# A change to a kernel

A Trainium2 kernel in raw Bass. Each change is traced through the code before it is run; then its result is given, and at the end why.

## The inputs

From the reference program:

~~~python
D_MODEL = 1024
BATCH = 1
SEQ = 256
DEPTH = 1
CTX_LEN = 256
GRID_W = 64
POOL_WINDOWS = (2, 4, 8, 16)
POOL_GROUPS = len(POOL_WINDOWS)
POOL_GROUP_DIM = 128
POOL_WIDTH = POOL_GROUPS * POOL_GROUP_DIM
GLA_HEADS = 4
GLA_DK = D_MODEL // 2
GLA_DV = D_MODEL
GLA_HK = GLA_DK // GLA_HEADS
GLA_HV = GLA_DV // GLA_HEADS
GLA_GATE_RANK = 16
GLA_GATE_NORMALIZER = 16.0
GLA_CHUNK = 64
N_BRANCHES = 2
IN_WIDTHS = (POOL_WIDTH, GLA_DK, GLA_DK, GLA_DV, GLA_DV, N_BRANCHES * D_MODEL, 2 * GLA_GATE_RANK)
IN_SPLITS = tuple(int(s) for s in np.cumsum(IN_WIDTHS)[:-1])
D_IN = int(sum(IN_WIDTHS))
N_GROUPS = 4
EXPERTS_PER_GROUP = 8
N_EXPERTS = N_GROUPS * EXPERTS_PER_GROUP
TOP_K_IN_GROUP = 2
D_EXPERT = D_MODEL // 2
MOD_CHUNKS = 6
EPS = 1e-6
DEPTH_2 = 2
HEAD_DIM = 64
N_MIXERS = 2
MOBA_HEADS = 16
MOBA_BLOCK = 256
MOBA_TOPK = 3
MOBA_Q_CHUNK = 32
DIL_GROUPS = ((128, 1), (512, 4), (2048, 16))
DIL_HEADS_PER_GROUP = 4
DIL_HEADS = DIL_HEADS_PER_GROUP * len(DIL_GROUPS)
def setup_inputs(seed=0):
    out = dict(first_inputs(seed))
    for name, value in second_inputs(seed + 1).items():
        if name != "x":
            out[name + "_2"] = value
    return out
def setup_inputs(seed=0):
    import zlib
    import numpy as np
    out = dict(_drawn_inputs(seed))
    spreads = {}
    factors = {'c_ctx': 3.33,
     'norm1_g': 3.456,
     'gla_a2_f': 3.613,
     'gla_a2_b': 3.747,
     'gla_onorm_g': 6.762,
     'pool_scale': 3.187,
     'router_grp_b': 64.0,
     'router_exp_b': 64.0,
     'norm2_g': 8.0}
    for name, (base, spread) in spreads.items():
        noise = np.random.default_rng([zlib.crc32(name.encode()), seed]).standard_normal(out[name].shape)
        drawn = base * np.exp(spread * noise) if base else spread * noise
        out[name] = jnp.asarray(drawn.astype(out[name].dtype))
    for name, factor in factors.items():
        out[name] = (out[name] * factor).astype(out[name].dtype)
    return out
~~~

## The kernel

This version passes the check below. Parts that the changes do not touch are left out, as marked.

~~~python
import numpy as np
import concourse.bass as bass
from concourse import mybir
from contextlib import ExitStack
P = 128
D = 1024
KT = D // P
T = 256
TT = T // P
CH = 64
NCH = T // CH
NH = 4
HV = 256
DK = NH * P
RANK = 16
POOLG = 4
WINDOWS = (2, 4, 8, 16)
NE, NG, EG = 32, 4, 8
# ... lines 19 to 26 left out
GATE_NORM = 16.0
# ... lines 28 to 30 left out
SC_W = 384
def constants():
    s, t = np.arange(P)[:, None], np.arange(P)[None, :]
    chunk = (s // CH) == (t // CH)
    inv = 1.0 / GATE_NORM
    parts = {
# ... lines 37 to 51 stand in the diff
    parts["sin"] = np.tile(np.sin(ang).astype(np.float32).T, (4, 1))
    parts["slot"] = np.broadcast_to(t % SLOTS + 1, (P, P))
# ... lines 54 to 59 stand in the diff
        at[name] = (n, a.shape[1])
        cols.append(a)
        n += a.shape[1]
    return at, np.ascontiguousarray(np.concatenate(cols, 1), np.float32)
def score_masks():
    out = []
    for span, dil in ((T, 1),) + tuple((w // d, d) for w, d in DIL):
        q, k = np.arange(T)[:, None], np.arange(T)[None, :]
# ... lines 68 to 72 left out
CONST_AT, _ = constants()
# ... lines 74 to 86 left out
EXPERTS_PER_TURN = 4
# ... lines 88 to 97 left out
def slab_plan():
    order = [("mod", 0), ("mod", 2), ("w_in", 2), ("mod", 1), ("mod", 3), ("w_in", 3), ("mod", 4), ("mod", 5), ("w_in", 1), ("mod", 6), ("w_in", 4), ("mod", 7), ("w_in", 0)]
# ... lines 100 to 110 left out
def bank_plan():
    order = [("vectors", 0, "V")]
# ... lines 113 to 120 left out
    order += [("mod_rows", 5, "A"), ("v", 2, "A"), ("v", 3, "A"), ("mod_bc", 5, "V"), ("qT", 0, "V"), ("qT", 1, "V")]
    order += [("mod_rows", 6, "A"), ("v", 4, "A"), ("v", 5, "A"), ("mod_bc", 6, "V"), ("mod_rows", 7, "A"), ("v", 6, "A"), ("v", 7, "A")]
    order += [("mod_bc", 7, "V"), ("mod_rows", 8, "A")]
    for h in range(NH + 1):
        if h < NH:
            order += [("s0", h, "A"), ("sT", (h, 0), "V"), ("sT", (h, 1), "V")]
        if h == 0:
            order += [("mod_bc", 8, "V")]
        else:
            order += [("o", h - 1, "A")] + [("mod_bc", h + 7, "V")] * (h > 1) + [("mod_rows", h + 8, "A")] * (h < NH)
# ... lines 131 to 141 stand in the diff
    for l in range(2):
        order += [("xT", (2 * l + 1, i), "V") for i in range(4)]
        order += [(f"ff{l}", (i, j), "V") for i in range(FF // 256) for j in range(2)]
        if l == 0:
            order += [("xT", (2, i), "V") for i in range(4)]
    return order
SLAB_AT = slab_plan()
_ORDER = bank_plan()
SLABS = list(SLAB_AT)
RING, AHEAD = 4, 10
# ... lines 152 to 156 left out
PARTS = {8: 2}
# ... lines 158 to 198 left out
BANK_AT = {(name, i): n for n, (name, i, _) in enumerate(_ORDER)}
OWNER = [o for _, _, o in _ORDER]
def build(nc, a, out):
# ... lines 202 to 206 left out
    AX = mybir.AxisListType
    ctx = ExitStack()
    with ctx:
# ... lines 210 to 213 left out
        NC = sum(w for _, w in CONST_AT.values())
        const = sb("const", [P, NC])
# ... lines 216 to 218 left out
        ident, ones = C("ident"), C("ones")
        K1 = 1024
        ARENA = 45 * K1 + 9 * SC_W
# ... lines 222 to 225 left out
        def at(o, *dims):
            n = int(np.prod(dims))
            assert o + n <= ARENA
            names = " ".join(f"x{i}" for i in range(len(dims)))
            v = arena[:, o:o + n] if o + n <= LOW else above[:, o - LOW:o - LOW + n]
            if len(dims) == 1:
                return v
            return v.rearrange(f"p ({names}) -> p {names}", **{f"x{i}": d for i, d in enumerate(dims)})
# ... lines 234 to 237 left out
        hT = at(18 * K1, KT, T)
# ... lines 239 to 249 left out
        y1 = at(27 * K1, POOLG, T)
# ... lines 251 to 260 left out
        utok = at(24 * K1, TT, DK)
        pooled = at(25 * K1, POOLG, T)
        osq = at(27 * K1 + 512, HV)
        mod_row = at(44 * K1, 2, 512)
        ez = [at(o * K1, 4, DK) for o in (40, 34)]
# ... lines 266 to 272 stand in the diff
        tmp = at(36 * K1, TT, D)
        h2tok = at(38 * K1, TT, D)
        ttok = at(20 * K1, TT, D)
        o_ = 36 * K1
        pick = at(o_, TT, EXPERTS_PER_TURN * SLOTS)
# ... lines 278 to 289 left out
        def split_at(name, o, *dims):
            t = nc.alloc_sbuf_tensor_at(name, [P, int(np.prod(dims))], F32R, offset=arena_at + 4 * o)
            names = " ".join(f"x{i}" for i in range(len(dims)))
            return t[:, :].rearrange(f"p ({names}) -> p {names}", **{f"x{i}": d for i, d in enumerate(dims)})
        xboth = split_at("xboth", 16 * K1, 2, KT, T)
        xlo, xhi = xboth[:, 0, :, :], xboth[:, 1, :, :]
        whi = split_at("whi", 24 * K1, WB, SLAB // 2)
        wlo = split_at("wlo", 28 * K1, WB, SLAB // 2)
        w3hi = split_at("w3hi", 36 * K1, SLAB // 2)
# ... lines 299 to 305 stand in the diff
        attlo = split_at("attlo", 32 * K1, KT, T)
        pT = [at(22 * K1, GROUP, SC_W), at(32 * K1, GROUP, SC_W)]
        by_cos = at(22 * K1 + GROUP * SC_W, 2, T)
        by_sin = at(35 * K1 + 512, 2, T)
# ... lines 310 to 336 left out
        zlo = split_at("zlo", 20 * K1, KT, T)
        w_pool = at(45 * K1, POOLG, P)
        w_lr = at(45 * K1 + 512, KT, 2 * RANK)
        w_rt = at(45 * K1 + 768, KT, NG + NE)
# ... lines 341 to 346 stand in the diff
        scale1 = sb("scale1", [P, 2, KT])
        lsum = sb("lsum", [P, TT, 2])
        nmean = sb("nmean", [P, TT])
        lss = sb("lss", [P, TT])
        lstd = sb("lstd", [P, TT])
        lrstd = sb("lrstd", [P, TT])
# ... lines 353 to 374 left out
        ring = ctx.enter_context(nc.psum_tensor("ring", [P, RB, 512], F32))
# ... lines 376 to 379 left out
        router_in = sem("router_weights_in")
# ... lines 381 to 386 left out
        landed = [sem(f"slab_landed{i}") for i in range(AHEAD)]
        used = sem("slab_used")
        bank_full = sem("bank_full")
        freed = {"V": sem("bank_freed_by_vector"), "A": sem("bank_freed_by_scalar")}
# ... lines 391 to 400 left out
        d_turned = sem("dense_tokens_turned")
        d_hT = sem("dense_tokens_ready")
        d_full = sem("dense_bank_full")
        d_act = sem("dense_scalar_done")
# ... lines 405 to 411 stand in the diff
        def freed_by(g):
            return freed[OWNER[g]], sum(o == OWNER[g] for o in OWNER[:g + 1])
        def moved(eng, name, i):
            eng.wait_ge(*freed_by(BANK_AT[name, i]))
        m0 = BANK_AT["moe", (0, "x", 0)]
# ... lines 417 to 422 left out
        def turn_moved(eng, it, kind, j, back=0):
# ... lines 424 to 427 left out
            eng.wait_ge(freed[o], it * per + before)
# ... lines 429 to 441 left out
        def half_of(h):
# ... lines 443 to 460 left out
            hi, lo = (t[:, 0:k * w].rearrange("p (k n) -> p k n", k=k) for t in pair)
# ... lines 462 to 507 left out
        def slab_freed(n):
            name, s = SLABS[n]
            if name == "moe":
                e, j = divmod(s, 3)
                turn, e = divmod(e, EXPERTS_PER_TURN)
# ... lines 513 to 548 left out
        def _(sp):
# ... lines 550 to 572 left out
            sp.dma_start(const[:, 0:P + 2], a["consts"][:, 0:P + 2]).then_inc(ident_in, 16)
# ... lines 574 to 577 left out
            def spread(dst, row, landing):
                sp.dma_start(dst, row.unsqueeze(0).to_broadcast([P, D])).then_inc(landing, 16)
            for (name, s), n in SLAB_AT.items():
                if (name, s) == ("w_in", 3):
                    sp.dma_start(const[:, P + 2:], a["consts"][:, P + 2:]).then_inc(consts_in, 16)
                if (name, s) == ("mod", 4):
                    sp.wait_ge(G["h_ready"], KT)
# ... lines 585 to 588 left out
                if (name, s) == ("w_in", 0):
                    sp.dma_start(w_rt[:, :, 0:NG], a["router_grp_w"][0].rearrange("(k p) n -> p k n", p=P)).then_inc(router_in, 16)
                    sp.dma_start(w_rt[:, :, NG:], a["router_exp_w"][0].rearrange("(k p) n -> p k n", p=P)).then_inc(router_in, 16)
                    sp.dma_start(rb[0:NG, :], a["router_grp_b"].rearrange("o n -> n o")).then_inc(router_in, 16)
                    sp.dma_start(rb[NG:NG + NE, :], a["router_exp_b"].rearrange("o n -> n o")).then_inc(router_in, 16)
                if (name, s) == ("w_in", 9):
                    load_expert(moe0, 0, 0)
                    spread(bc_n2, a["norm2_g"][0], bc2_in)
                    sp.dma_start(xres, a["x"][0].rearrange("(a p) n -> p a n", p=P)).then_inc(x_again, 16)
# ... lines 598 to 604 stand in the diff
                    sp.wait_ge(*slab_freed(BEFORE[n]))
                    sp.dma_start(v[:, 0:4, :], src[:, 0:4, :]).then_inc(mod_half_in, 16)
                    sp.dma_start(v[:, 4:, :], src[:, 4:, :]).then_inc(landed[SLOT_OF[n]], 16)
                elif name != "moe":
                    load(n, slab_source(name, s))
                    for l in range(2):
                        if n == SLAB_AT[f"qkv{l}", 0] + RING:
                            if l:
                                sp.wait_ge(G["ht_ready"], 4 * 4)
# ... lines 614 to 616 left out
                elif 2 <= s < looped or s >= looped + per * (TURNS - 2):
# ... lines 618 to 621 left out
                    elif SLOT_OF[n] == 5:
                        sp.wait_ge(G["z_ready"], 4)
                    elif SLOT_OF[n] == 9:
                        sp.wait_ge(G["ht_ready"], 4)
                        sp.wait_ge(bank_full, BANK_AT["router", 1] + 1)
                    elif SLOT_OF[n] == 8:
                        sp.wait_ge(used, OPENED)
                        sp.wait_ge(G["ttok_ready"], 2)
# ... lines 630 to 632 left out
                elif s == looped:
# ... lines 634 to 640 left out
                    sp.wait_ge(G["flag_ready"], 1)
# ... lines 642 to 653 left out
            for i in range(4):
                tt, q = divmod(i, 2)
                sp.wait_ge(G["ht_ready"], 4 * 5 + i + 1)
                f = slice(512 * q, 512 * q + 512)
                sp.dma_start(out[0][tt * P:(tt + 1) * P, f], hres[:, tt, f]).then_inc(G["out_stored"], 16)
            sp.wait_ge(G["out_stored"], 16 * 4)
        @block.scalar
        def _(act):
            n_step = [0]
            def link(ins):
                n_step[0] += 1
                ins.then_inc(a_step, 1)
                act.wait_ge(a_step, n_step[0])
            def take(name, i):
                act.wait_ge(bank_full, BANK_AT[name, i] + 1)
                return bank_of(name, i)
# ... lines 670 to 685 left out
            def split_hi(h):
# ... lines 687 to 693 left out
                raw, hi, _ = half_of(h)
# ... lines 695 to 699 left out
            def pre_hi(i):
                raw, hi, _ = pre_half(i)
# ... lines 702 to 817 left out
            def low_parts(name, i):
                c = pair_step(name, i)
                for j in range(2):
# ... lines 821 to 825 left out
                    elif j == 0 and c >= 14:
                        act.wait_ge(G["mixed"], c - 13)
                    act.activation(lows[:, c % 2, j, :], b[:, 0:T], ACT.Copy).then_inc(G["mlow_ready"], 1)
            def gated(name, i, dst, func):
                moved(act, name, (i, 1))
                act.activation(dst[:, 2 * i:2 * i + 2, :], lows[:, pair_step(name, i) % 2, :, :], func).then_inc(G["gated"], 1)
# ... lines 832 to 837 left out
            for i in range(8):
# ... lines 839 to 841 left out
                if i == 1:
                    moved(act, "oT", 3)
                    act.activation(ghi, gT, ACT.Copy).then_inc(G["ghi_ready"], 1)
                if i == 2:
                    moved(act, "y1", 1)
                    act.activation(yhi, y1, ACT.Copy).then_inc(G["yhi_ready"], 1)
# ... lines 848 to 851 left out
            for i in range(4):
                low_parts("ygla", i)
                split_hi(14 + i + WB)
                act.wait_ge(G["z_ready"], i + 1)
                v = slice(2 * i, 2 * i + 2)
                act.activation(zhi[:, v, :], sq[:, v, :], ACT.Copy).then_inc(G["zhi_ready"], 1)
            for h in range(18 + WB, MIXER_HALVES):
                split_hi(h)
            def token_std(n, tt, src, dst, eps, bias=0.0):
                act.activation(dst, src, ACT.Square, bias=bias, accum_out=lss[:, tt:tt + 1]).then_inc(G["ssq_ready"], 1)
                act.wait_ge(G["ssq_ready"], TT * n + tt + 1)
                act.activation(lstd[:, tt:tt + 1], lss[:, tt:tt + 1], ACT.Sqrt, bias=oeps[:, eps:eps + 1], scale=1.0 / D).then_inc(G["lstd_ready"], 1)
# ... lines 864 to 868 left out
            def residual_square(tt, q, n):
                f = slice(512 * q, 512 * q + 512)
                act.wait_ge(G["x1_ready"], n)
                if n > 2:
                    act.wait_ge(G["ssq_half"], n - 2)
                act.activation(at(44 * K1 + 512 * tt, 512), xres[:, tt, f], ACT.Square, accum_out=lsum[:, tt, q:q + 1]).then_inc(G["ssq_half"], 1)
            def residual_std(tt):
                act.wait_ge(G["ssq_half"], tt + 3)
                act.activation(lss[:, tt:tt + 1], lsum[:, tt, 0:1], ACT.Identity, bias=lsum[:, tt, 1:2]).then_inc(G["ssq_ready"], 1)
                act.wait_ge(G["ssq_ready"], tt + 1)
                act.activation(lstd[:, tt:tt + 1], lss[:, tt:tt + 1], ACT.Sqrt, bias=oeps[:, 0:1], scale=1.0 / D).then_inc(G["lstd_ready"], 1)
            def h_turned(i):
# ... lines 881 to 889 stand in the diff
            residual_square(0, 0, 1)
# ... lines 891 to 907 stand in the diff
            act.activation(drop, m2, ACT.Exp).then_inc(G["rexp_ready"], 1)
            moved(act, "mod_bc", 11)
            act.wait_ge(G["ttok_ready"], 2)
            for g in range(4):
                p_ = slice(32 * g, 32 * g + 32)
                act.activation(gain[p_, :], bc_g2[p_, D // 4 * g:D // 4 * (g + 1)], ACT.Copy).then_inc(G["gain_ready"], 1)
            def expert_turn(it):
                def out_of(kind, j, dst, b):
                    act.wait_ge(bank_full, turn_full(it, kind, j))
                    act.activation(dst, b, ACT.Copy).then_inc(freed["A"], 1)
                out_of("x", 0, xs[:, 0:4, :, :], turn_bank("x", 0).rearrange("p (k j s) -> p k j s", k=4, j=EXPERTS_PER_TURN))
                for j in range(EXPERTS_PER_TURN):
                    act.wait_ge(bank_full, turn_full(it, "up", j))
                    act.activation(s1, turn_bank("up", j)[:, 0:P], ACT.Silu).then_inc(G["s1_ready"], 1)
# ... lines 922 to 925 left out
            act.wait_ge(G["flag_ready"], 1)
            with act.If(act.value_load(flag[0:1, 0:1]) > 0):
                for i in range(4):
# ... lines 929 to 931 left out
                    act.activation(hT[:, 4 * q:4 * q + 4, tt * P:(tt + 1) * P], b, ACT.Copy).then_inc(d_hT, 1)
# ... lines 933 to 940 left out
            def x_high(n, i):
                tt, q = divmod(i, 2)
                b = take("xT", (n, i)).rearrange("p (k t) -> p k t", k=4)
                act.activation(xhi[:, 4 * q:4 * q + 4, tt * P:(tt + 1) * P], b, ACT.Copy).then_inc(G["xhi_ready"], 1)
            def layer_std(n, tt):
                act.wait_ge(G["centred_sum"], TT * (n - 1) + tt + 1)
                token_std(n + 1, tt, rsum_[:, tt, :], squared[1 - n % 2], 1, bias=nmean[:, tt:tt + 1])
            square_roots()
            for tt in range(TT):
                act.wait_ge(G["put_done"], 8 * NE)
# ... lines 951 to 1076 left out
        def _(dve):
            n_step = [0]
            def link(ins):
                n_step[0] += 1
                ins.then_inc(v_step, 1)
                dve.wait_ge(v_step, n_step[0])
            def take(name, i):
                dve.wait_ge(bank_full, BANK_AT[name, i] + 1)
                return bank_of(name, i)
            def step(ins):
                ins.then_inc(v_step, 1)
                n_step[0] += 1
            def split_lo(h):
                if h >= len(HALVES):
                    return
                raw, hi, lo = half_of(h)
# ... lines 1093 to 1095 left out
                    dve.tensor_tensor(in_half(lo, 1), of_half(raw, 1), in_half(hi.bitcast(F32), 1), ALU.subtract).then_inc(G["split_ready"], 1)
                else:
                    dve.tensor_tensor(lo, raw, hi.bitcast(F32), ALU.subtract).then_inc(G["split_ready"], 1)
            def pre_lo(i):
                raw, hi, lo = pre_half(i)
                dve.wait_ge(G["prehi_ready"], i + 1)
                dve.tensor_tensor(lo, raw, hi.bitcast(F32), ALU.subtract).then_inc(G["prelo_ready"], 1)
# ... lines 1103 to 1112 left out
            dve.tensor_copy(cols[:, :], b[:, 0:NVEC]).then_inc(freed["V"], 1)
# ... lines 1114 to 1119 left out
            def mod_bc(s):
# ... lines 1121 to 1124 left out
                dve.tensor_tensor(dst, b, dst, ALU.add).then_inc(freed["V"], 1)
# ... lines 1126 to 1130 left out
                    dve.tensor_scalar(src[:, tt, :], src[:, tt, :], nstd[:, TT * n + tt:TT * n + tt + 1], None, ALU.mult).then_inc(G["tn_ready"], 1)
# ... lines 1132 to 1134 left out
                dve.tensor_copy(xT[:, 4 * q:4 * q + 4, tt * P:(tt + 1) * P], b).then_inc(freed["V"], 1)
# ... lines 1136 to 1138 left out
                dve.tensor_tensor(hlo[:, v, :], x_mod[:, v, :], hhi[:, v, :].bitcast(F32), ALU.subtract).then_inc(G["hlo_ready"], 1)
# ... lines 1140 to 1142 left out
                dve.tensor_tensor(clo[:, v, :], c_mod[:, v, :], chi[:, v, :].bitcast(F32), ALU.subtract).then_inc(G["clo_ready"], 1)
# ... lines 1144 to 1154 left out
                    dve.tensor_scalar(x_mod[:, kt, :], xT[:, kt, :], scale1[:, 0, kt:kt + 1], mod[:, kt, 0:1], ALU.mult, ALU.add).then_inc(G["h_ready"], 1)
                dve.wait_ge(G["h_ready"], 4 * q + 4)
                if q == 0:
                    dve.tensor_copy(hhi[:, v, :], x_mod[:, v, :]).then_inc(G["hhi_ready"], 1)
# ... lines 1159 to 1179 left out
                dve.tensor_copy(kT[:, 2 * i:2 * i + 2, :], kT_bank(i).rearrange("p (h t) -> p h t", h=2)).then_inc(G["kT_ready"], 1)
# ... lines 1181 to 1186 left out
                    dve.tensor_tensor(v, v, ez[half][:, 2 * (st % 2):2 * (st % 2) + 2, :], ALU.subtract).then_inc(G["L_ready"], 1)
# ... lines 1188 to 1228 left out
                dve.tensor_tensor(dst, src, f.unsqueeze(3).to_broadcast([P, NH, f.shape[2], CH]), ALU.mult).then_inc(G["keys_ready"], 1)
# ... lines 1230 to 1236 left out
                dve.tensor_copy(full_[:, :, end, :], queries[:, :, end, :]).then_inc(G["keys_ready"], 1)
# ... lines 1238 to 1245 left out
            for h in range(NH):
                if h >= 2:
                    dve.wait_ge(bank_full, BANK_AT["o", h - 2] + 1)
                for d in range(2):
# ... lines 1250 to 1254 left out
                    dve.tensor_copy(cross[:, h % 2, d, far], b[:, d, far]).then_inc(freed["V"], 1)
                dve.wait_ge(v_step, n_step[0])
                for k in range(2):
                    dve.tensor_tensor(cross[:, h % 2, k, P * k:P * k + P], diagonal[:, 0, k, :], diagonal[:, 1, k, :], ALU.add).then_inc(G["cross_ready"], 1)
                dve.wait_ge(G["cross_ready"], 2 * h + 2)
# ... lines 1260 to 1262 left out
            dve.wait_ge(G["ostd_ready"], 1)
            link(dve.reciprocal(orstd[:, :, :], orstd[:, :, :]))
            for tt in range(TT):
                v = otok[:, tt, :].rearrange("p (h v) -> p h v", h=NH)
                dve.tensor_tensor(v, v, orstd[:, tt, :].unsqueeze(2).to_broadcast([P, NH, HV]), ALU.mult).then_inc(G["on_ready"], 1)
            split_lo(0)
            split_lo(1)
            def parts_added(name, i):
                c = pair_step(name, i)
                for j in range(2):
                    b = take(name, (i, j))
                    s = lows[:, c % 2, j, :]
                    dve.wait_ge(G["mlow_ready"], 2 * c + j + 1)
                    dve.tensor_tensor(s, b[:, T:2 * T], s, ALU.add).then_inc(freed["V"], 1)
                return lows[:, c % 2, :, :]
            parts_added("g", 0)
            for i in range(2):
                ins = dve.tensor_copy(pooled[:, 2 * i:2 * i + 2, :], take("pool", i).rearrange("p (g t) -> p g t", g=2))
                ins.then_inc(freed["V"], 1)
            split_lo(WB)
            parts_added("g", 1)
            for i in range(2):
# ... lines 1285 to 1287 left out
                ins.then_inc(freed["V"], 1)
# ... lines 1289 to 1292 left out
            for i in range(4):
                tt, q = divmod(i, 2)
                b = take("oT", i).rearrange("p (k r t) -> p k r t", k=2, r=2)
                dve.wait_ge(G["gated"], (2, 4)[q])
# ... lines 1297 to 1299 left out
                ins.then_inc(freed["V"], 1)
            split_lo(3 + WB)
            for i in range(8):
                parts_added("gate", i)
                split_lo(4 + i + WB)
                if i == 1:
                    dve.wait_ge(G["ghi_ready"], 1)
                    dve.tensor_tensor(glo, gT, ghi.bitcast(F32), ALU.subtract).then_inc(G["glo_ready"], 1)
# ... lines 1308 to 1316 stand in the diff
                moved(dve, "ypool", (i, 1))
                dve.tensor_tensor(sq[:, 2 * i:2 * i + 2, :], s, gates[:, 2 * i:2 * i + 2, :], ALU.mult).then_inc(G["mixed"], 1)
                if i % 2:
                    split_lo(12 + i // 2 + WB)
            def z_low(i):
                dve.wait_ge(G["zhi_ready"], i + 1)
                v = slice(2 * i, 2 * i + 2)
                dve.tensor_tensor(zlo[:, v, :], sq[:, v, :], zhi[:, v, :].bitcast(F32), ALU.subtract).then_inc(G["zlo_ready"], 1)
            for i in range(4):
# ... lines 1326 to 1328 left out
                dve.tensor_tensor(v, s, v, ALU.mult).then_inc(G["mixed"], 1)
                dve.wait_ge(G["mixed"], 5 + i)
                z = sq[:, 2 * i:2 * i + 2, :]
                dve.tensor_tensor(z, z, v, ALU.add).then_inc(G["z_ready"], 1)
# ... lines 1333 to 1336 left out
            def rstd(n, tt):
                dve.wait_ge(G["lstd_ready"], TT * n + tt + 1)
# ... lines 1339 to 1345 left out
            half = [slice(512 * q, 512 * q + 512) for q in range(2)]
            moved(dve, "mod_bc", 11)
            dve.wait_ge(x_again, 16)
            def residual_of_mixer(tt, q):
                f = half[q]
                link(dve.tensor_tensor(tmp[:, tt, f], acc[:, tt, f], bc_g1[:, f], ALU.mult))
# ... lines 1352 to 1360 stand in the diff
            residual_of_mixer(0, 0)
            residual_of_mixer(1, 0)
            gained(0, 0, 1)
            gained(1, 0, 2)
            summed_tile(0, 0)
            residual_of_mixer(0, 1)
            gained(0, 1, 3)
            normed(0)
            summed_tile(0, 1)
# ... lines 1370 to 1376 stand in the diff
                return v.unsqueeze(3).to_broadcast([P, TT, NG, EG])
            def of_tiles(v):
                return v.unsqueeze(2).to_broadcast([P, TT, NG])
            first8 = C("desc8").unsqueeze(1).unsqueeze(1).to_broadcast([P, TT, NG, EG])
            first4 = C("desc4").unsqueeze(1).to_broadcast([P, TT, NG])
            step(dve.tensor_reduce(m1, lge, AX.X, ALU.max))
            link(dve.tensor_reduce(gm, lgg, AX.X, ALU.max))
            step(dve.tensor_tensor(eq, lge, of_groups(m1), ALU.is_equal))
            dve.tensor_tensor(gdiff, lgg, of_tiles(gm), ALU.subtract).then_inc(G["lg_diff"], 1)
            link(dve.tensor_tensor(geq, lgg, of_tiles(gm), ALU.is_equal))
            step(dve.tensor_tensor(key, eq, first8, ALU.mult))
            link(dve.tensor_tensor(gkey, geq, first4, ALU.mult))
            step(dve.tensor_reduce(km, key, AX.X, ALU.max))
# ... lines 1390 to 1397 stand in the diff
            link(dve.tensor_reduce(km, key, AX.X, ALU.max))
            link(dve.tensor_tensor(two, first8, of_groups(km), ALU.is_equal))
            link(dve.tensor_tensor(eq, one, two, ALU.add))
            by_group = "p a (g e) -> p a g e"
            dve.tensor_tensor(chosen[:, :, :].rearrange(by_group, g=NG), eq, of_groups(grp), ALU.mult).then_inc(G["chosen_ready"], 1)
            dve.tensor_tensor(m2, m2, m1, ALU.subtract).then_inc(G["lg_diff"], 1)
            slot_row = C("slot")
            def picked(it):
                slots = slot_row[:, 0:SLOTS].unsqueeze(1).unsqueeze(1).to_broadcast([P, TT, EXPERTS_PER_TURN, SLOTS])
                at_ = pos[:, :, bass.ds(it * EXPERTS_PER_TURN, EXPERTS_PER_TURN)].unsqueeze(3).to_broadcast([P, TT, EXPERTS_PER_TURN, SLOTS])
                dve.tensor_tensor(pick.rearrange("p a (j s) -> p a j s", s=SLOTS), slots, at_, ALU.is_equal).then_inc(G["pick_ready"], 1)
            def weighed(it):
                for j in range(EXPERTS_PER_TURN):
                    for tt in range(TT):
                        e_ = bass.ds(it * EXPERTS_PER_TURN + j, 1)
                        dve.tensor_scalar(put[:, j, tt, :], slot_row, pos[:, tt, e_], comb[:, tt, e_], ALU.is_equal,
                                          ALU.mult).then_inc(G["put_ready"], 1)
            rank = take("rank", 0)[:, 0:TT * NE].rearrange("p (a e) -> p a e", a=TT)
            dve.wait_ge(G["chosen_ready"], 1)
            dve.tensor_tensor(pos[:, :, 0:NE], rank, chosen[:, :, :], ALU.mult).then_inc(freed["V"], 1)
            moved(dve, "rank", 0)
            picked(0)
            dve.wait_ge(G["rexp_ready"], 2)
# ... lines 1421 to 1427 left out
            dve.tensor_tensor(comb[:, :, 0:NE].rearrange(by_group, g=NG), one, of_groups(grp), ALU.mult).then_inc(G["comb_ready"], 1)
            dve.wait_ge(G["comb_ready"], 1)
            step(dve.scalar_tensor_tensor(over[:, :, :], pos[:, :, 0:NE], float(CAP), comb[:, :, 0:NE], ALU.is_gt, ALU.mult))
            dve.tensor_reduce(n_over[:, 0:1], take("count", 0)[:, 0:NE], AX.X, ALU.max).then_inc(freed["V"], 1)
            moved(dve, "count", 0)
            dve.tensor_scalar(flag[:, :], n_over[:, 0:1], float(CAP), None, ALU.is_gt).then_inc(G["flag_ready"], 1)
            dve.wait_ge(G["flag_ready"], 1)
            overflow = dve.value_load(flag[0:1, 0:1])
            dve.wait_ge(G["gain_ready"], 4)
            def expert_turn(it):
                def out_of(kind, j, dst, b):
                    dve.wait_ge(bank_full, turn_full(it, kind, j))
                    dve.tensor_copy(dst, b).then_inc(freed["V"], 1)
                out_of("x", 1, xs[:, 4:8, :, :], turn_bank("x", 1).rearrange("p (k j s) -> p k j s", k=4, j=EXPERTS_PER_TURN))
                weighed(it)
                for j in range(EXPERTS_PER_TURN):
                    by_row = "p (r f) -> p f r"
                    dve.wait_ge(G["s1_ready"], it * EXPERTS_PER_TURN + (j + 1))
                    dve.tensor_tensor(hid.rearrange("p (f r) -> p f r", f=4), s1.rearrange(by_row, f=4),
                                      turn_bank("up", j)[:, P:2 * P].rearrange(by_row, f=4), ALU.mult).then_inc(freed["V"], 1)
                    turn_moved(dve, it, "up", j)
                    dve.transpose(hidT.rearrange("p f s -> p (f s)"), hid).then_inc(G["hidT_ready"], 1)
                    if j == 0:
                        out_of("w", 1, putT[:, 2:4, :], turn_bank("w", 1).rearrange("p (j t) -> p j t", j=2))
                    dve.wait_ge(bank_full, turn_full(it, "down", j))
# ... lines 1453 to 1462 left out
                    dve.tensor_copy(dcol, over[:, :, bass.ds(e, 1)].to_broadcast([P, TT, P])).then_inc(G["dcol_ready"], 1)
# ... lines 1464 to 1471 left out
                        dve.tensor_tensor(v, v, dcomb.unsqueeze(1).to_broadcast([P, 2, T]), ALU.mult).then_inc(G["dsilu_scaled"], 1)
# ... lines 1473 to 1484 left out
                dve.tensor_tensor(xlo[:, 4 * q:4 * q + 4, tt * P:(tt + 1) * P], b, v, ALU.subtract).then_inc(freed["V"], 1)
# ... lines 1486 to 1489 left out
                    dve.scalar_tensor_tensor(hres[:, tt, f], acc[:, tt, f], lrstd[:, tt:tt + 1], fin_g[:, f], ALU.mult, ALU.mult).then_inc(G["ht_ready"], 1)
# ... lines 1491 to 1531 left out
            for l in range(2):
# ... lines 1533 to 1545 left out
                    dve.scalar_tensor_tensor(by_sin, b, scale, st, ALU.mult, ALU.mult).then_inc(G["rope_read"], 1)
                    dve.wait_ge(*rotated_by(l, i))
                    dve.tensor_tensor(dst[:, 0, :], by_cos[:, 0, :], by_sin[:, 1, :], ALU.subtract)
                    dve.tensor_tensor(dst[:, 1, :], by_cos[:, 1, :], by_sin[:, 0, :], ALU.add).then_inc(G["rot_ready"], 1)
                def masked(g, j):
# ... lines 1551 to 1554 left out
                    dve.tensor_tensor(sc[:, j, :], ring[:, j, 0:SC_W], masks[:, g if l else 0, :], ALU.add).then_inc(G["masked"], 1)
# ... lines 1556 to 1559 left out
                    dve.tensor_reduce(nmax[:, 1, h:h + 1], sc[:, j, P:SC_W], AX.X, ALU.max, negate=True).then_inc(G["max_ready"], 1)
# ... lines 1561 to 1570 left out
                    dve.tensor_tensor(by_head(att[:, g % 3, :, :]), src, f, ALU.mult).then_inc(G["scaled_ready"], 1)
# ... lines 1572 to 1583 left out
                    dve.tensor_tensor(attlo[:, v, :], b, atthi[:, v, :].bitcast(F32), ALU.subtract).then_inc(G["attlo_ready"], 1)
# ... lines 1585 to 1631 left out
                    dve.tensor_tensor(grouped(f12), over_groups(least[:, :, :]), grouped(n12), ALU.subtract).then_inc(G["share_diff"], 1)
# ... lines 1633 to 1658 left out
                        dve.tensor_tensor(s[:, j, :], b[:, T:2 * T], s[:, j, :], ALU.add).then_inc(freed["V"], 1)
# ... lines 1660 to 1662 left out
                    dve.scalar_tensor_tensor(v, s, 0.0, s, ALU.max, ALU.mult).then_inc(G["hsq_ready"], 1)
                    dve.wait_ge(G["hid_ready"], 2 * c + 1)
                    dve.tensor_tensor(hidlo[:, i % HB, :, :], v, hidhi[:, i % HB, :, :].bitcast(F32), ALU.subtract).then_inc(G["hid_ready"], 1)
# ... lines 1666 to 1674 left out
        def _(pe):
            def bank(name, i):
                g = BANK_AT[name, i]
                if g >= RB:
                    pe.wait_ge(*freed_by(g - RB))
                return bank_of(name, i)
# ... lines 1681 to 1684 left out
            def full(ins):
                ins.then_inc(bank_full, 1)
            def done(ins):
                ins.then_inc(used, 1)
            def turn(name, i, src, tt, q):
                b = bank(name, i)
                for j in range(4):
                    kt = 4 * q + j
                    ins = pe.transpose(b[:, j * P:(j + 1) * P], src[:, tt, kt * P:(kt + 1) * P], ident)
                full(ins)
# ... lines 1695 to 1782 left out
            def mod_bc(s):
                moved(pe, "mod_rows", s)
                full(pe.matmul(bank("mod_bc", s), C("selb"), mod_slot(s), start=True, stop=True))
            def t_columns(h, hi, lo, tt):
                wh, wl = weights(h)
                ks = wh.shape[1]
                t_ = slice(tt * P, (tt + 1) * P)
# ... lines 1790 to 1798 left out
            def t_half(h, hi, lo, k0, first, last, f0, tiles=(0, 1), ready=None):
                wh, wl = weights(h)
                ks, w = wh.shape[1], wh.shape[2]
                for tt in tiles:
                    t_ = slice(tt * P, (tt + 1) * P)
# ... lines 1804 to 1840 left out
            def t_pre(o, i, hi, lo, tt):
                u = PRE[i][2]
                _, wh, wl = pre_half(i)
                t_ = slice(tt * P, (tt + 1) * P)
# ... lines 1845 to 1969 left out
            def read_out(h):
                hv = slice(h * HV, (h + 1) * HV)
                pe.wait_ge(G["cross_ready"], 2 * h + 2)
                moved(pe, "s0", h)
                b = bank("o", h)
                for tt in range(TT):
                    bo, t_ = b[:, tt * HV:(tt + 1) * HV], slice(tt * P, (tt + 1) * P)
# ... lines 1977 to 1981 left out
            pe.wait_ge(G["keys_ready"], 14)
# ... lines 1983 to 2008 left out
            for i in range(2):
                b = bank("y1", i)
# ... lines 2011 to 2013 left out
                full(ins)
            for i in range(2, 4):
                paired("g", i, i, hboth)
            pe.wait_ge(G["on_ready"], 2)
            for i in range(4):
# ... lines 2019 to 2024 stand in the diff
            pe.wait_ge(G["glo_ready"], 1)
            for i in range(4):
                paired("ygla", i, 14 + i, gboth)
            def z_ready(kt):
                pe.wait_ge(G["zlo_ready"], kt // 2 + 1)
            h = HALF_AT["w_o", 0, 0]
            for i in range(2):
                t_half(h + i, zhi, zlo, KT // 2 * i, i == 0, i == 1, 0, ready=z_ready).then_inc(summed, 1)
            for i in range(2):
                t_half(h + 2 + i, zhi, zlo, KT // 2 * i, i == 0, i == 1, 512, tiles=(0,))
            for i in range(2):
                t_half(h + 2 + i, zhi, zlo, KT // 2 * i, i == 0, i == 1, 512, tiles=(1,)).then_inc(summed, 1)
            def opened(tt):
                for f in range(0, D, 512):
# ... lines 2039 to 2072 stand in the diff
            pe.matmul(b[:, 0:NE], C("upto"), chosen[:, 0, :], start=True, stop=True)
            pe.matmul(b[:, NE:2 * NE], C("upto"), chosen[:, 1, :], start=True, stop=False)
            full(pe.matmul(b[:, NE:2 * NE], ones, chosen[:, 0, :], start=False, stop=True))
            b = bank("count", 0)
            pe.matmul(b[:, 0:NE], ones, chosen[:, 0, :], start=True, stop=False)
            full(pe.matmul(b[:, 0:NE], ones, chosen[:, 1, :], start=False, stop=True))
            s0 = SLAB_AT["moe", 0]
            pe.wait_ge(G["ttok_ready"], 2)
            def experts(it, first, last=False):
# ... lines 2082 to 2099 left out
                def down_slab(j):
# ... lines 2101 to 2106 left out
                    parts = parted if at_slot in PARTS else [slot[at_slot]]
                    rows_ = [p_[:, D * i:D * (i + 1)] for p_ in parts for i in range(4 // len(parts))]
                    return [[w[:, D // 4 * g:D // 4 * (g + 1)] for g in range(4)] for w in rows_]
                pe.wait_ge(G["pick_ready"], it + 1)
# ... lines 2111 to 2193 left out
            for l in range(2):
                h0 = HALF_AT[f"qkv{l}", 0, 0]
                def project(i, kt):
# ... lines 2197 to 2210 left out
                    for j in range(2):
                        o, first, last = b[:, j * T:(j + 1) * T], kt == 0 and j == 0, kt == KT - 1
                        if kind == "v":
                            t_ = slice(j * P, (j + 1) * P)
# ... lines 2215 to 2265 left out
                def proj_step(g, tt, k):
# ... lines 2267 to 2269 left out
                    t_ = slice(tt * P, (tt + 1) * P)
                    hi, lo = atthi[:, 2 * g + k, t_], attlo[:, 2 * g + k, t_]
# ... lines 2272 to 2388 left out
~~~

## The check

Each version is built for the chip and then run in the instruction-level simulator with its race detector on. The run must end, and the outputs must be finite and agree with the reference within bounds. A version can fail by a data race, a semaphore race, a deadlock, NaN or inf, wrong values, a read of memory that it has not written, or a refusal by the build. The simulator fills memory that was never written with NaN and refuses most reads of bytes that still belong to an earlier tile.

## Change 1, to the kernel above

~~~diff
--- before.py
+++ after.py
@@ -37,15 +37,8 @@
         "ident": s == t,
         "sel": np.broadcast_to((s[:, :1] % 32 == np.arange(2)[None, :]) * 1.0, (P, 2)),
         "ones": np.ones((P, P)),
-        "cum_f": (chunk & (s <= t)) * inv, "cum_b": (chunk & (s >= t)) * inv,
-        "upto": s <= t, "from": s >= t,
-        "suf": (s > t) * inv, "pre": (s < t) * inv, "all": np.full((P, P), inv),
+        "upto": s <= t,
     }
-    for g, w in enumerate(WINDOWS):
-        lo = np.clip(t % CH - w // 2, 0, CH)
-        hi = np.clip(t % CH + w // 2, 0, CH)
-        inside = chunk & (s % CH >= lo) & (s % CH < hi)
-        parts[f"pool{g}"] = inside / (hi - lo) - (s == t)
     freq = (1.0 / (10000.0 ** (np.arange(0, HD, 2, dtype=np.float32) / HD))).astype(np.float32)
     ang = np.arange(T, dtype=np.float32)[:, None] * freq[None, :]
     parts["cos"] = np.tile(np.cos(ang).astype(np.float32).T, (4, 1))
@@ -54,6 +47,15 @@
     parts["selb"] = np.broadcast_to((s[:, :1] % 32 == 0) * 1.0, (P, P))
     parts["desc4"] = np.broadcast_to(np.arange(4, 0, -1.0), (P, 4))
     parts["desc8"] = np.broadcast_to(np.arange(8, 0, -1.0), (P, 8))
+    parts.update({
+        "cum_f": (chunk & (s <= t)) * inv, "cum_b": (chunk & (s >= t)) * inv, "from": s >= t,
+        "suf": (s > t) * inv, "pre": (s < t) * inv, "all": np.full((P, P), inv),
+    })
+    for g, w in enumerate(WINDOWS):
+        lo = np.clip(t % CH - w // 2, 0, CH)
+        hi = np.clip(t % CH + w // 2, 0, CH)
+        inside = chunk & (s % CH >= lo) & (s % CH < hi)
+        parts[f"pool{g}"] = inside / (hi - lo) - (s == t)
     at, cols, n = {}, [], 0
     for name, a in parts.items():
         a = np.asarray(a, np.float32)
@@ -131,11 +133,10 @@
     order += [("u", 0, "A"), ("u", 1, "A")] + [("g", (0, j), "V") for j in range(2)]
     order += [("pool", i, "V") for i in range(2)] + [("g", (1, j), "V") for j in range(2)] + [("y1", i, "V") for i in range(2)]
     order += [("g", (i, j), "V") for i in range(2, 4) for j in range(2)] + [("oT", i, "V") for i in range(4)]
-    for name, n in (("gate", 8), ("ypool", 4), ("ygla", 4)):
-        order += [(name, (i, j), "V") for i in range(n) for j in range(2)]
-    for tt in range(TT):
-        order += [("hT", 2 * tt, "A"), ("hT", 2 * tt + 1, "A"), ("router", tt, "A")]
-    order += [("logits", 0, "V")]
+    order += [("gate", (i, j), "V") for i in range(8) for j in range(2)] + [("base", 0, "V")]
+    for name in ("ypool", "ygla"):
+        order += [(name, (i, j), "V") for i in range(4) for j in range(2)]
+    order += [("hT", i, "A") for i in range(3)] + [("router", 0, "V"), ("hT", 3, "A"), ("router", 1, "V")]
     order += [("rank", 0, "V"), ("count", 0, "V")]
     order += [("moe", (turn, kind, j), o) for turn in range(TURNS) for kind, j, o in TURN]
     order += [("xT", (0, i), "V") for i in range(4)]
@@ -266,7 +267,6 @@
         bc_g1, bc_sh2, bc_n2 = (at(o * K1, D) for o in (16, 17, 26))
         bc_gain2, bc_g2 = (at(ARENA - o * K1, D) for o in (1, 2))
         xres = at(22 * K1, TT, D)
-        lgT = at(44 * K1 + 512, T)
         eq, key, one, two, next_ = (at(44 * K1 + 768 + TT * NE * i, TT, NG, EG) for i in range(5))
         m1, m2, km, geq, gkey, grp, gdiff, gexp, drop, w1_, w2_ = (at(45 * K1 + 128 + TT * NG * i, TT, NG) for i in range(11))
         gm, gkm, gsum = (at(45 * K1 + 256 + TT * i, TT) for i in range(3))
@@ -299,7 +299,8 @@
         w3lo = split_at("w3lo", 34 * K1, SLAB // 2)
         hres = at(20 * K1, TT, D)
         rsum_ = at(22 * K1, TT, D)
-        fin_g = at(ARENA - K1, D)
+        dead = CONST_AT["cum_f"][0]
+        fin_g = const[:, dead:dead + D]
         ln_mix = at(38 * K1, 2, D)
         ln_mlp = at(40 * K1, 2, D)
         atthi = split_at("atthi", 42 * K1, KT, T)
@@ -341,6 +342,7 @@
         a2 = at(36 * K1 + 256, DK)
         rb = sb("rb", [NG + NE, 1])
         rows = sb("rows", [P, P])
+        base, logits, shift2 = rows[:, 0:NG + NE], rows[:, NG + NE:(1 + TT) * (NG + NE)], rows[:, 108:108 + KT]
         cols = sb("cols", [P, NVEC])
         scol = at(45 * K1 + 1056, KT, 32)
         mod = sb("mod", [P, 2 * KT, 2])
@@ -405,7 +407,7 @@
         d_vec = sem("dense_hidden_ready")
         v_step = sem("vector_step")
         a_step = sem("scalar_step")
-        names = "x1_ready ssq_ready lstd_ready centred_sum ht_ready hid_ready hlow_ready hsq_ready hhi_ready hlo_ready chi_ready clo_ready prehi_ready prelo_ready pre_used kT_done kc_done kT_ready ghi_ready glo_ready yhi_ready ylo_ready mlow_ready gated mixed zhi_ready zlo_ready abs_ready L_ready lr_ones whi_ready split_ready xhi_ready xlo_ready atthi_ready chosen_ready flag_ready pick_ready put_ready dcol_ready dsilu_scaled scol_zero scol_ready square_ready nstd_ready tn_ready mod_ready c_ready exp1_ready lr_part keys_ready cross_ready h_ready ez_ready ostd_ready on_ready z_ready lg_diff rexp_ready comb_ready ssq_half out_stored eps_ready ttok_ready gain_ready s1_ready hidT_ready put_done projected rope_read rot_ready value_ready scored masked max_ready exp_ready turned_done pT_ready weighted_done att_ready share_diff share_exp scaled_ready crossed_done attlo_ready".split()
+        names = "x1_ready tmp_ready base_ready ssq_ready lstd_ready centred_sum ht_ready hid_ready hlow_ready hsq_ready hhi_ready hlo_ready chi_ready clo_ready prehi_ready prelo_ready pre_used kT_done kc_done kT_ready ghi_ready glo_ready yhi_ready ylo_ready mlow_ready gated mixed zhi_ready zlo_ready abs_ready L_ready lr_ones whi_ready split_ready xhi_ready xlo_ready atthi_ready chosen_ready flag_ready pick_ready put_ready dcol_ready dsilu_scaled scol_zero scol_ready square_ready nstd_ready tn_ready mod_ready c_ready exp1_ready lr_part keys_ready cross_ready h_ready ez_ready ostd_ready on_ready z_ready lg_diff rexp_ready comb_ready ssq_half out_stored eps_ready ttok_ready gain_ready s1_ready hidT_ready put_done projected rope_read rot_ready value_ready scored masked max_ready exp_ready turned_done pT_ready weighted_done att_ready share_diff share_exp scaled_ready crossed_done attlo_ready".split()
         G = {n: sem(n) for n in names}
         def bank_of(name, i):
             return ring[:, BANK_AT[name, i] % RB, :]
@@ -598,7 +600,8 @@
                 if (name, s) == ("w_o", 1):
                     sp.wait_ge(*freed_by(BANK_AT["ypool", (3, 1)]))
                     load_expert(moe0 + 1, 1, 0)
-                if (name, s) == ("moe", AHEAD):
+                if (name, s) == ("gla_br", 0):
+                    sp.wait_ge(bank_full, BANK_AT["y1", 1] + 1)
                     spread(fin_g, a["final_norm_g"], fin_in)
                 if (name, s) == ("mod", MODS[-1]):
                     v, src = view(n, KT, 512), slab_source(name, s)
@@ -881,9 +884,6 @@
                 tt, q = divmod(i, 2)
                 b = take("hT", i).rearrange("p (k t) -> p k t", k=4)
                 act.activation(hT[:, 4 * q:4 * q + 4, tt * P:(tt + 1) * P], b, ACT.Copy).then_inc(freed["A"], 1)
-            def logits_out(tt):
-                b = take("router", tt)[0:NG + NE, 0:P]
-                act.activation(lgT[0:NG + NE, tt * P:(tt + 1) * P], b, ACT.Identity, bias=rb[:, 0:1]).then_inc(freed["A"], 1)
             def token_rows(tt):
                 dst = ttok[:, tt, :].rearrange("p (k r) -> p r k", k=KT)
                 act.activation(dst, h2tok[:, tt, :].rearrange("p (r k) -> p r k", k=KT), ACT.Copy).then_inc(G["ttok_ready"], 1)
@@ -891,17 +891,14 @@
             residual_square(1, 0, 2)
             residual_square(0, 1, 3)
             residual_std(0)
-            h_turned(0)
-            h_turned(1)
+            for i in range(3):
+                h_turned(i)
             residual_square(1, 1, 4)
             residual_std(1)
-            act.wait_ge(router_in, 16 * 4)
-            logits_out(0)
-            h_turned(2)
             h_turned(3)
-            logits_out(1)
-            token_rows(0)
-            token_rows(1)
+            for tt in range(TT):
+                act.wait_ge(G["ht_ready"], 2 * tt + 2)
+                token_rows(tt)
             act.wait_ge(G["lg_diff"], 1)
             act.activation(gexp, gdiff, ACT.Exp).then_inc(G["rexp_ready"], 1)
             act.wait_ge(G["lg_diff"], 2)
@@ -1308,9 +1305,22 @@
                 if i == 2:
                     dve.wait_ge(G["yhi_ready"], 1)
                     dve.tensor_tensor(ylo, y1, yhi.bitcast(F32), ALU.subtract).then_inc(G["ylo_ready"], 1)
+                if i == 4:
+                    on_diagonal = at(31 * K1, KT, P)
+                    moved(dve, "mod_bc", 7)
+                    link(dve.tensor_tensor(on_diagonal, bc_sh2.rearrange("p (k f) -> p k f", k=KT), ident.unsqueeze(1).to_broadcast([P, KT, P]), ALU.mult))
+                    link(dve.tensor_reduce(shift2, on_diagonal, AX.X, ALU.add))
+                if i == 5:
+                    weighted_shift = at(31 * K1, KT, NG + NE)
+                    dve.wait_ge(router_in, 16 * 4)
+                    link(dve.tensor_tensor(weighted_shift, w_rt, shift2.unsqueeze(2).to_broadcast([P, KT, NG + NE]), ALU.mult))
+                    link(dve.tensor_reduce(base, weighted_shift.rearrange("p k e -> p e k"), AX.X, ALU.add))
+                    b_ = base[0:NG + NE, :]
+                    dve.scalar_tensor_tensor(b_, ident[0:NG + NE, 0:NG + NE], rb[:, 0:1], b_, ALU.mult, ALU.add).then_inc(G["base_ready"], 1)
             dve.wait_ge(bc2_in, 16)
             moved(dve, "mod_bc", 9)
             link(dve.scalar_tensor_tensor(bc_gain2, bc_gain2, 1.0, bc_n2, ALU.add, ALU.mult))
+            dve.tensor_copy(base, take("base", 0)[:, 0:NG + NE]).then_inc(freed["V"], 1)
             dve.wait_ge(G["gated"], 12)
             for i in range(4):
                 s = parts_added("ypool", i)
@@ -1352,9 +1362,10 @@
                 dve.tensor_tensor(xres[:, tt, f], tmp[:, tt, f], xres[:, tt, f], ALU.add).then_inc(G["x1_ready"], 1)
             def gained(tt, q, n):
                 dve.wait_ge(G["x1_ready"], n)
-                step(dve.tensor_tensor(tmp[:, tt, half[q]], xres[:, tt, half[q]], bc_gain2[:, half[q]], ALU.mult))
+                dve.tensor_tensor(tmp[:, tt, half[q]], xres[:, tt, half[q]], bc_gain2[:, half[q]], ALU.mult).then_inc(G["tmp_ready"], 1)
             def normed(tt):
                 rstd(0, tt)
+                dve.wait_ge(G["tmp_ready"], tt + 3)
                 for f in half:
                     dve.scalar_tensor_tensor(h2tok[:, tt, f], tmp[:, tt, f], lrstd[:, tt:tt + 1], bc_sh2[:, f], ALU.mult, ALU.add).then_inc(G["ht_ready"], 1)
             dve.wait_ge(*finished(HALF_AT["w_o", 0, 1]))
@@ -1370,7 +1381,11 @@
             residual_of_mixer(1, 1)
             gained(1, 1, 4)
             normed(1)
-            b = take("logits", 0)[:, 0:TT * (NG + NE)].rearrange("p (a n) -> p a n", a=TT)
+            b = logits.rearrange("p (a n) -> p a n", a=TT)
+            moved(dve, "base", 0)
+            for tt in range(TT):
+                dve.scalar_tensor_tensor(b[:, tt, :], take("router", tt)[:, 0:NG + NE], lrstd[:, tt:tt + 1], base, ALU.mult, ALU.add).then_inc(freed["V"], 1)
+            moved(dve, "router", 1)
             lgg = b[:, :, 0:NG]
             lge = b[:, :, NG:].rearrange("p a (g e) -> p a g e", g=NG)
             def of_groups(v):
@@ -1390,8 +1405,7 @@
             link(dve.tensor_reduce(gkm, gkey, AX.X, ALU.max))
             step(dve.tensor_tensor(one, first8, of_groups(km), ALU.is_equal))
             link(dve.tensor_tensor(grp, first4, of_tiles(gkm), ALU.is_equal))
-            dve.scalar_tensor_tensor(next_, one, -3.0e38, lge, ALU.mult, ALU.add).then_inc(freed["V"], 1)
-            moved(dve, "logits", 0)
+            link(dve.scalar_tensor_tensor(next_, one, -3.0e38, lge, ALU.mult, ALU.add))
             link(dve.tensor_reduce(m2, next_, AX.X, ALU.max))
             link(dve.tensor_tensor(eq, next_, of_groups(m2), ALU.is_equal))
             link(dve.tensor_tensor(key, eq, first8, ALU.mult))
@@ -2019,6 +2033,9 @@
                 turn("oT", i, otok, *divmod(i, 2))
             for i in range(8):
                 paired("gate", i, 4 + i, hboth)
+            b = bank("base", 0)
+            pe.wait_ge(G["base_ready"], 1)
+            full(pe.matmul(b[:, 0:NG + NE], ones, base, start=True, stop=True))
             pe.wait_ge(G["ylo_ready"], 1)
             for i in range(4):
                 paired("ypool", i, 12 + i // 2, yboth, 2 * (i % 2))
@@ -2039,34 +2056,27 @@
                     ins = pe.matmul(acc[:, tt, f:f + 512], ident, xres[:, tt, f:f + 512], start=True, stop=False, skip_group_check=True)
                 ins.then_inc(used, 1)
             def turned_tile(i):
-                pe.wait_ge(G["ht_ready"], i + 1)
-                turn("hT", i, h2tok, *divmod(i, 2))
+                pe.wait_ge(G["tmp_ready"], (1, 3, 2, 4)[i])
+                turn("hT", i, tmp, *divmod(i, 2))
             def routed(tt, q):
                 moved(pe, "hT", 2 * tt + q)
                 for kt in range(4 * q, 4 * q + 4):
                     t_ = slice(tt * P, (tt + 1) * P)
-                    ins = pe.matmul(bank_of("router", tt)[0:NG + NE, 0:P], w_rt[:, kt, :], hT[:, kt, t_], start=(kt == 0), stop=(kt == KT - 1))
+                    ins = pe.matmul(bank_of("router", tt)[:, 0:NG + NE], hT[:, kt, t_], w_rt[:, kt, :], start=(kt == 0), stop=(kt == KT - 1))
                 return ins
-            turned_tile(0)
-            turned_tile(1)
-            pe.wait_ge(G["x1_ready"], 3)
-            opened(0)
+            for i in range(3):
+                turned_tile(i)
             pe.wait_ge(router_in, 16 * 4)
+            bank("router", 0)
+            routed(0, 0)
+            turned_tile(3)
+            full(routed(0, 1))
+            bank("router", 1)
+            routed(1, 0)
+            full(routed(1, 1))
             for tt in range(TT):
-                if tt:
-                    turned_tile(2)
-                    turned_tile(3)
-                bank("router", tt)
-                routed(tt, 0)
-                full(routed(tt, 1))
-            b = bank("logits", 0)
-            for tt in range(TT):
-                moved(pe, "router", tt)
-                o = tt * (NG + NE)
-                ins = pe.transpose(b[:, o:o + NG + NE], lgT[0:NG + NE, tt * P:(tt + 1) * P], ident[0:NG + NE, 0:NG + NE])
-            full(ins)
-            pe.wait_ge(G["x1_ready"], 4)
-            opened(1)
+                pe.wait_ge(G["x1_ready"], tt + 3)
+                opened(tt)
             b = bank("rank", 0)
             kept_busy(b, 2)
             pe.wait_ge(G["chosen_ready"], 1)
~~~

### Trace

1. The hunks, in order.
- `constants()`: `cum_f`, `cum_b`, `from`, `suf`, `pre`, `all` and `pool0..3` move to the end of `const`.
- `bank_plan`: `base` (V) enters after `gate`; `router` becomes V; `logits` goes; the order ends hT0, hT1, hT2, router0, hT3, router1.
- `lgT` goes; `fin_g` moves into `const`; `base`, `logits` and `shift2` are views of `rows`; `tmp_ready` and `base_ready` are new.
- SP loads `fin_g` at `("gla_br", 0)`.
- ACT: `logits_out` goes, `h_turned` is reordered, `token_rows` waits on `ht_ready`.
- DVE: `shift2` and `base` are computed in the gate loop, `base` is copied back, `gained` increments `tmp_ready`, and logits are formed from the `router` banks.
- PE: a `base` matmul, transposes of `tmp`, operand roles swapped in `routed`, `opened` moved last.

2. The algebra. The old h2 is tmp·rstd + shift, and logits were h2·W + rb. New: `router` = tmp·W, then times `lrstd`, plus `base`. `on_diagonal[p,k,f]` = sh2[128k+f]·I[p,f], reduced over f, gives sh2[128k+p]. That is the layout of `w_rt` ("(k p) n -> p k n"). Summing over k leaves a partial per partition. `b_` adds rb[e] on row e for e < 36. `ones` summed over 128 partitions gives shift·W + rb on every partition. The values agree.

3. `rows` columns: base 0:36, logits 36:108, shift2 108:116, inside 128 and disjoint. The printed old use is the vectors bank, which DVE took before copying to `cols`, so that PE reading is over. The `base` steps use `link` between reduce, multiply and reduce, and the last one increments `base_ready`, on which PE waits. The copy back into `base` could overwrite PE's operand, but `take("base", 0)` waits for the matmul's own `bank_full`. Its next reader follows `moved(dve, "base", 0)`.

4. Are the sources of `base` landed? Slabs 6 and 7 of `mod` are the second shift; `moved(dve, "mod_bc", 7)` waits for the later of them in V order. `w_rt` and `rb` are four DMAs, and `router_in` ≥ 64 is the full count. SP issues them at `w_in` 0, early. ACT's removed `router_in` wait protected `rb`, which now only DVE reads here, after its own wait.

5. Does base deadlock? PE issues gate 0..7, then waits for `base_ready`, which DVE raises at i = 5, needing gate banks up to 5. PE supplies those first. DVE takes `base` after gate 7 and before ypool, as in the plan, so V counts match. ypool moves one bank on; DVE frees base before it takes ypool (0,0). The body of `paired` is left out; its buffers cannot be traced further.

6. Bank totals: the old stretch was 16+8+8+6+1 = 39, the new 16+1+8+8+6 = 39. `moe` keeps its ring position. V frees run base, ypool, ygla, router0, router1, rank, count; DVE does them in that order. A frees run hT0..3; ACT does them in that order.

7. `const`: six blocks of 128 are 768 columns, four pool blocks 512, total 1280. `fin_g` takes 1024 of them: through `pool1`. `upto`, `ones`, `cos`, `sin`, `slot`, `desc4`, `desc8` and `selb` precede `cum_f`, so they survive. Could GLA or pool readers be running? SP waits for `bank_full` past y1 (1). y1 reads `pooled`, which came from the pool banks; PE matmuls complete in program order, as the Trainium skill's TensorE page says. DVE's mask reads reach PE through `cross_ready`, waited in `read_out`. The region is dead by then.

8. Can that SP wait block? y1 needs u, pool, and g 0 and 1. gla_br holds halves 14 on; gate (4 on) and branch halves 12, 13 precede it. Earlier slabs suffice for y1, and the later `w_o` 1 wait already demands more. The slab names in `slab_plan` are left out.

9. `tmp_ready` on DVE: gained (0,0)=1, (1,0)=2, (0,1)=3, (1,1)=4. PE waits (1,3,2,4) for i = 0..3, that is (0,0), (0,1), (1,0), (1,1): each matches. `normed(0)` waits 3 and `normed(1)` waits 4, replacing the `step` ordering. Each gained waits for the `x1_ready` of the add that read tmp.

10. Who overwrites `tmp` while PE transposes it? `pick` starts at 36K too, but `picked(0)` follows `take("rank", 0)`, which PE fills after hT3. ACT's `gain` follows `lg_diff` 2, hence router1 full. SP's slot 9 waits for router 1, slot 8 for `OPENED` and both token rows. These cover the new reader.

11. hT may now be written earlier, before `normed`. The first write follows `bank_full` of hT0, issued after every w_o matmul; bc_sh2 at 17K..18K lies below hT at 18K. `ttok` covers zlo at 20K; token rows follow hT3's `take`, so w_o is finished. `h2tok` is complete for tile tt at `ht_ready` 2·tt+2, exactly the new wait.

12. ACT and PE waits. ACT: squares 1..3, std 0, hT0..2, square 4, std 1, hT3. Tiles 0..2 need only tmp 1, 3, 2, none behind `normed`; DVE's `normed(0)` needs std 0, which ACT does first. PE issues turned 0..2, router half, turned 3. Ring reuse with four banks: hT3 needs hT0 freed, router1 hT1, rank hT2, count router0. No cycle. `opened` still waits `x1_ready` 3 and 4, after acc's readers.

13. Router group: kt 0 starts, kt 7 stops, turned_tile(3) writes another bank meanwhile. Output [128, 36] fp32 fits a bank. The DVE logits instruction has one PSUM tensor, one SBUF tensor and a pointer scalar, legal. `moved(dve, "router", 1)` orders both logits before `m1`. `next_` now reads SBUF and is linked.

14. `eq` at 44K+768 overlaps the square scratch of tile 1. `rstd(0, 1)` waits for ACT's std, after those squares.

15. The scratch at 31K, 1024 words, in the gate loop: its neighbours in the map are left out (whi/wlo names there belong to later layers), so no conflict can be shown.

16. Nothing printed fails. The riskiest new access is PE's read of `tmp`, closed by `take("rank", 0)` before `picked(0)`; next is `fin_g` over constants, closed by the y1 `bank_full` wait. The unseen occupant of 31K is the residual doubt. The forecast is that it passes.

Verdict before the run: it passes the check (chance of passing: 79 in 100).

### Result

The version failed with a data race.

~~~text
PsumBankConflict: PSUM bank conflict (core 0): DVE READ(ring) and the earlier PE WRITE(ring) both use PSUM bank 2, partitions 0-31, and nothing orders them: the earlier instruction is PE instruction #1556 and engine DVE is only synchronized with PE instructions through #1552.
Prior Instruction I-5681 :  PE Matmult out=[dt.float32@ring_set+1024:[[2048, 128], [1, 36]]] in=[dt.float32@above_set+2044:[[4480, 128], [1, 36]], dt.float32@arena_set+20224:[[45056, 128], [1, 128]]] start_tensor_calc=False stop_tensor_calc=True tile_size=(128, 128) tile_position=(0, 0)  update:S[bank_full]++1
Current Instruction I-2416 : DVE TensorScalarPtr wait:S[bank_full]>=131 out=[dt.float32@rows_set+36:[[128, 128], [1, 36]]] in=[dt.float32@ring_set+1024:[[2048, 128], [1, 36]], dt.float32@lrstd_set:[[2, 128], [1, 1]], dt.float32@rows_set:[[128, 128], [1, 36]]] op0=AluOpType.mult reverse0=False op1=AluOpType.add reverse1=False apply_transpose=False is_tensor_scalar_addr=False is_scalar_tensor_tensor=True is_tensor_tensor_scan=False negate_second_output=False  update:S[bank_freed_by_vector]++1
~~~

## Trying a fix

The earlier instruction is PE's kt 7 matmul of `router` 0: its `hT` operand starts at 20224 = 18·1024 + 7·256, and it increments `bank_full`. The current one is DVE's logits read of that bank after `bank_full` 131. The plan numbers `router` 0 as 130, `hT` 3 as 131, and 130 % 4 is bank 2. PE, however, calls `turned_tile(3)` before `full(routed(0, 1))`, so the 131st increment is that of `hT` 3 and DVE passes early. The change's `bank_plan` line set this off. A repair can make plan order equal the order of the increments. Swapping the two in the plan does so and keeps the transpose between the router halves; moving PE's call would give that up. The printed fills of `base`, `router` 1, `rank` and `count` already match.

~~~diff
--- before.py
+++ after.py
@@ -137,5 +137,5 @@
     for name in ("ypool", "ygla"):
         order += [(name, (i, j), "V") for i in range(4) for j in range(2)]
-    order += [("hT", i, "A") for i in range(3)] + [("router", 0, "V"), ("hT", 3, "A"), ("router", 1, "V")]
+    order += [("hT", i, "A") for i in range(4)] + [("router", i, "V") for i in range(2)]
     order += [("rank", 0, "V"), ("count", 0, "V")]
     order += [("moe", (turn, kind, j), o) for turn in range(TURNS) for kind, j, o in TURN]
~~~

`hT` 3 becomes 130 and `router` 0 becomes 131, so DVE waits for 132, which is `router` 0's own increment. With four banks, `router` 0 reuses `hT` 0, `router` 1 `hT` 1, `rank` `hT` 2 and `count` `hT` 3, all freed by ACT without waiting on those fills. The bank total and each owner's order stay. The remaining risk is a later fault in the moved `fin_g` or in expert buffers, which the first failure may have hidden. Chance of passing: 84 in 100.

The patched version passed the check.

The pass confirms that planned and issued order now agree, with no later fault showing in the check; it was not run on a chip. The patch cures the fault. It gives up no part of the change: the transpose stays between the router halves, and `routed(0, 0)` already waited for `hT` 0, whose bank `router` 0 now reuses. No other printed place needs mending.

## Why change 1 failed

A wait on a counting semaphore names no producer: `take` waits for plan position + 1, whichever bank's `full` brings the count there. This rule comes from the code; the message shows the unordered pair, DVE's wait for 131 and the matmul's own increment of the same semaphore. Before the change, each tile's two transposes and then its router group were issued in plan order, so each count meant its own bank.

A chip is exposed too: the Trainium skill's PSUM page says a TensorE write and a VectorE access to one bank and quadrant at once raise `PSUM_COLLISION`, and an early read can take a partial sum. DVE's own work in `normed(1)` may often delay the read, but nothing guarantees it; not run.

The trace in hindsight. Step 12 is where the fault was missed, though what it states holds. It recorded "turned 0..2, router half, turned 3" for PE, yet never tested the order of the `full` increments. Step 1 had written the plan as "hT0, hT1, hT2, router0, hT3, router1"; setting the two side by side was enough.

Step 6 compared the order of V and A frees with the plan but never the order of `full` calls, the third counter that the plan numbers. Step 13 passed the same spot with "turned_tile(3) writes another bank meanwhile": the bank differs, but the semaphore is shared.

The printed lines `full(ins)` in `turn`, `full(routed(0, 1))` after `turned_tile(3)`, and `act.wait_ge(bank_full, BANK_AT[name, i] + 1)` with its DVE twin showed it. Step 16's "Nothing printed fails" is therefore false. The 39 banks, the 1280 columns and the `tmp_ready` values recount correctly, and the patched version keeps all three.

To carry over. When a planned order numbers the values of a shared counting semaphore, and a change interleaves two bank fills, compare the order of the final increments with the plan entry by entry, as well as the frees.
